# A change to a kernel

A Trainium2 kernel in Tile for eight cores. Each change is traced through the code before it is run; then its result is given, and at the end why.

## The inputs

From the reference program:

~~~python
D_MODEL = 1024
BATCH = 1
SEQ = 256
DEPTH = 1
RNN_WIDTH = 1024
RNN_BLOCKS = 16
RNN_BLOCK_DIM = RNN_WIDTH // RNN_BLOCKS
CONV_WIDTH = 4
LRU_C = 8.0
N_HEADS = 8
HEAD_DIM = 128
ATTN_WIDTH = N_HEADS * HEAD_DIM
ROPE_DIM = HEAD_DIM // 4
ROPE_THETA = 500000.0
MOBA_BLOCK = 256
MOBA_TOPK = 3
Q_CHUNK = 256
N_EXPERTS = 32
TOP_K = 4
D_EXPERT = 1024
SWIGLU_LIMIT = 7.0
SWIGLU_ALPHA = 1.702
EXPERT_ROWS = 256
EPS = 1e-6
NEG = -1e30
kernel_name = 'hybrid_rglru_moba_moe'
_drawn_inputs = setup_float32
def setup_float32(seed: int = 0) -> dict:
    key = jax.random.key(0)
    ks = jax.random.split(key, 21)
    f32 = jnp.float32
    def nrm(k, shape, scale):
        return jax.random.normal(k, shape, f32) * scale
    in_cols = 2 * RNN_WIDTH + 3 * ATTN_WIDTH + 2 * D_MODEL
    u = jax.random.uniform(ks[9], (DEPTH, RNN_WIDTH), f32, minval=0.9, maxval=0.999)
    s_lam = u ** (1.0 / LRU_C)
    return {
        'x': nrm(ks[0], (BATCH, SEQ, D_MODEL), 1.0),
        'norm_mix_g': 1.0 + nrm(ks[1], (DEPTH, D_MODEL), 0.02),
        'w_in': nrm(ks[2], (DEPTH, D_MODEL, in_cols), D_MODEL ** -0.5),
        'conv_w': nrm(ks[3], (DEPTH, CONV_WIDTH, RNN_WIDTH), CONV_WIDTH ** -0.5),
        'conv_b': nrm(ks[4], (DEPTH, RNN_WIDTH), 0.01),
        'lru_wx': nrm(ks[5], (DEPTH, RNN_BLOCKS, RNN_BLOCK_DIM, RNN_BLOCK_DIM), RNN_BLOCK_DIM ** -0.5),
        'lru_bx': nrm(ks[6], (DEPTH, RNN_WIDTH), 0.01),
        'lru_wa': nrm(ks[7], (DEPTH, RNN_BLOCKS, RNN_BLOCK_DIM, RNN_BLOCK_DIM), RNN_BLOCK_DIM ** -0.5),
        'lru_ba': nrm(ks[8], (DEPTH, RNN_WIDTH), 0.01),
        'lru_a_param': jnp.log(s_lam) - jnp.log1p(-s_lam),
        'w_proj_rnn': nrm(ks[10], (DEPTH, RNN_WIDTH, D_MODEL), RNN_WIDTH ** -0.5),
        'w_proj_attn': nrm(ks[11], (DEPTH, ATTN_WIDTH, D_MODEL), ATTN_WIDTH ** -0.5),
        'w_out': nrm(ks[12], (DEPTH, D_MODEL, D_MODEL), D_MODEL ** -0.5),
        'norm_ffn_g': 1.0 + nrm(ks[13], (DEPTH, D_MODEL), 0.02),
        'router_w': nrm(ks[14], (DEPTH, D_MODEL, N_EXPERTS), D_MODEL ** -0.5),
        'router_b': nrm(ks[15], (DEPTH, N_EXPERTS), 0.01),
        'expert_w_gu': nrm(ks[16], (DEPTH, N_EXPERTS, D_MODEL, 2 * D_EXPERT), D_MODEL ** -0.5),
        'expert_b_gu': nrm(ks[17], (DEPTH, N_EXPERTS, 2 * D_EXPERT), 0.01),
        'expert_w_down': nrm(ks[18], (DEPTH, N_EXPERTS, D_EXPERT, D_MODEL), D_EXPERT ** -0.5),
        'expert_b_down': nrm(ks[19], (DEPTH, N_EXPERTS, D_MODEL), 0.01),
        'norm_final_g': 1.0 + nrm(ks[20], (D_MODEL,), 0.02),
    }
def setup_float32(seed=0):
    import zlib
    import numpy as np
    out = dict(_drawn_inputs(seed))
    spreads = {}
    factors = {'lru_bx': 21.683,
     'lru_ba': 34.255,
     'expert_b_gu': 8.0,
     'expert_b_down': 8.0,
     'norm_final_g': 8.727,
     'router_b': 2.706}
    for name, (base, spread) in spreads.items():
        noise = np.random.default_rng([zlib.crc32(name.encode()), seed]).standard_normal(out[name].shape)
        drawn = base * np.exp(spread * noise) if base else spread * noise
        out[name] = __import__('jax').numpy.asarray(drawn.astype(out[name].dtype))
    for name, factor in factors.items():
        out[name] = (out[name] * factor).astype(out[name].dtype)
    return out
def setup_inputs():
    return {k: jnp.asarray(v).astype(jnp.bfloat16) for k, v in setup_float32(0).items()}
~~~

## The kernel

This version passes the check below. Parts that the changes do not touch are left out, as marked.

~~~python
import numpy as np
import ml_dtypes
import concourse.bass as bass
import concourse.tile as tile
from concourse import mybir
BF = mybir.dt.bfloat16
F32 = mybir.dt.float32
F16 = mybir.dt.float16
I32 = mybir.dt.int32
ALU = mybir.AluOpType
E = mybir.EngineType
# ... lines 12 to 18 stand in the diff
        "w_in": (None, None, C8),
        "conv_w": (None, None, C8),
        "conv_b": (None, C8),
        "lru_wx": (None, C8, None, None),
# ... lines 23 to 28 left out
        "expert_b_gu": (None, C8, None),
        "expert_w_down": (None, C8, None, None),
        "expert_b_down": (None, C8, None),
    }
def _consts():
    i = np.arange(128)
# ... lines 35 to 71 stand in the diff
    cs = np.zeros((32, 2, 256))
    for h in range(2):
        cs[16 * h:16 * h + 16, 0] = np.cos(ang).T
        cs[16 * h:16 * h + 16, 1] = np.sin(ang).T
    def pack(dd, dt):
        off, o = {}, 0
        for k, v in dd.items():
            off[k] = (o, o + v.shape[1])
# ... lines 80 to 91 stand in the diff
    V, S, T, P_, SP = nc.vector, nc.scalar, nc.tensor, nc.gpsimd, nc.sync
    x = ins["x"]
    X = mybir.AxisListType.X
    with (
        tc.sbuf_pool(name="cst", bufs=1) as cst,
        tc.sbuf_pool(name="keep", bufs=1) as keep,
        tc.sbuf_pool(name="ring", bufs=RING) as ring,
        tc.psum_pool(name="ps", bufs=8) as pp,
        tc.manual_schedule(engines={mybir.EngineType.PE, mybir.EngineType.DVE, mybir.EngineType.Activation}),
    ):
# ... lines 102 to 113 stand in the diff
        wgu, wdn = ins["expert_w_gu"], ins["expert_w_down"]
        prev = []
        def load_stream(dst, ap, back=2):
            d = SP.dma_start(out=dst, in_=ap)
            if len(prev) >= back:
                tc.add_manual_dep(
                    d.ins, prev[-back].ins.name,
                    mybir.DependencyInfo(mybir.DependencyClass.Sync, mybir.DependencyReason.DATA),
# ... lines 122 to 128 stand in the diff
            mhalf = cst.tile([128, 2], F32, name="mhalf")
            V.memset(mhalf[:], -0.5)
            def warm_pe(n, name):
                wp = psum([128, 512], name=name)
                for i in range(n):
                    T.matmul(wp[:], lhsT=ones[:], rhs=wz[:], start=(i == 0), stop=(i == n - 1))
            warm_pe(14, "warm0")
            x_sb = fr.tile([128, 2, 1024], BF, name="x_sb")
            for b in range(2):
                SP.dma_start(out=x_sb[:, b, :], in_=x[0, 128 * b:128 * b + 128, :])
            gmix = fr.tile([8, 128], BF, name="gmix")
            S.dma_start(out=gmix[:], in_=ins["norm_mix_g"][0].rearrange("(c p) -> c p", p=128))
            S.dma_start(out=ca[:], in_=ca_d[:, :])
            wi = fr.tile([128, 8, 896], BF, name="wi")
# ... lines 143 to 149 stand in the diff
            wpr = fr.tile([128, 8, 128], BF, name="wpr")
            wpa = fr.tile([128, 8, 128], BF, name="wpa")
            wo = fr.tile([128, 1024], BF, name="wo")
            SP.dma_start(out=wpr[:], in_=ins["w_proj_rnn"][0, :, bass.ds(pid * 128, 128)].rearrange("(k p) f -> p k f", p=128))
            SP.dma_start(out=wpa[:], in_=ins["w_proj_attn"][0, :, bass.ds(pid * 128, 128)].rearrange("(k p) f -> p k f", p=128))
            SP.dma_start(out=wo[:], in_=ins["w_out"][0])
            xL = keep.tile([128, 256], BF, name="xL")
# ... lines 157 to 171 stand in the diff
                    dst, src = late.pop(0)
                    SP.dma_start(out=dst, in_=src)
            wg, wd = {}, {}
            for e in range(4):
                for k in range(4):
                    t = ring.tile([128, 4096], BF, name="wt", tag="wt")
                    v = t[:].rearrange("p (k f) -> p k f", k=2)
                    src = wgu[0, e, 256 * k:256 * k + 256, :].rearrange("(k p) f -> p k f", p=128)
                    for i in range(2):
                        load_stream(v[:, i, :], src[:, i, :], back=3)
                        late_load()
                    wg[e, k] = v
                if e < 3:
                    for k in range(2):
                        t = ring.tile([128, 4096], BF, name="wt", tag="wt")
                        v = t[:].rearrange("p (k f) -> p k f", k=4)
                        src = wdn[0, e, 512 * k:512 * k + 512, :].rearrange("(k p) f -> p k f", p=128)
                        for i in range(2):
                            load_stream(v[:, 2 * i:2 * i + 2, :], src[:, 2 * i:2 * i + 2, :], back=3)
                            late_load()
                        wd[e, k] = v
                else:
                    src = wdn[0, e].rearrange("(k p) f -> p k f", p=128)
# ... lines 195 to 203 stand in the diff
            identh = cst.tile([128, 128], F16, name="identh")
            V.tensor_copy(identh[:], ident)
            rcw = fr.tile([128, 2], F32, name="rcw")
# ... lines 207 to 217 stand in the diff
            xn = fr.tile([128, 2, 1024], F16, name="xn")
            S.activation(xn[:, 1, 0:512], x_sb[:, 1, 0:512], ACTF.Copy, scale=rcol[:, 1:2])
# ... lines 220 to 226 stand in the diff
                    for b in range(2):
                        cc = 4 * h + c
                        T.transpose(tp[:, c, 128 * b:128 * b + 128], xn[:, b, 128 * cc:128 * cc + 128], identh[:])
                for c in range(4):
                    cc = 4 * h + c
                    if h == 0:
                        V.tensor_scalar(xg[:, cc, :], tp[:, c, :], gm_c[:, cc:cc + 1], None, op0=ALU.mult)
                    else:
                        S.activation(xg[:, cc, :], tp[:, c, :], ACTF.Copy, scale=gm_c[:, cc:cc + 1])
# ... lines 236 to 240 left out
            P_.dma_start(out=prow[8:12, :], in_=ins["conv_w"][0])
            P_.dma_start(out=prow[12:13, :], in_=ins["conv_b"][:, :])
            P_.dma_start(out=lws[:, 0, :], in_=ins["lru_wx"][0].rearrange("g i j -> (g i) j"))
# ... lines 244 to 259 left out
            with tc.collective(replica_groups=G8, shared_outs=[zr[:]], sems=1) as cc:
                inc = cc.remote_dma_broadcast_einops(zr[:], zs[:], remote_sem=cc.sems[0], rearrange="R P S F -> S P R F")
                cc.wait_inc(cc.sems[0], inc, acquire=[zr[:]])
            pps = psum([128, 32], BF, name="pps")
            T.transpose(pps[:], prow[:], ident[0:32, 0:32])
            par = keep.tile([128, 32], F32, name="par")
            V.tensor_copy(par[:], pps[:])
            cvd = fr.tile([128, 4, 128], BF, name="cvd")
            for t in range(4):
                V.tensor_scalar(cvd[:, t, :], ident, par[:, 8 + t:9 + t], None, op0=ALU.mult)
# ... lines 270 to 272 left out
            S.activation(c1[:, 0:1], par[:, 15:16], ACTF.Softplus, scale=-1.0)
            V.tensor_scalar(c1[:, 1:2], c1[:, 0:1], -2.0, None, op0=ALU.mult)
            V.tensor_scalar(c1[:, 0:1], c1[:, 0:1], -4.0, None, op0=ALU.mult)
            for g in range(2):
# ... lines 277 to 288 stand in the diff
            def Z(j):
                return zrf[:, bass.ds(((j + ((pid + (j + 1)) >> 3)) & 7) * 256, 256)]
            rx = fr.tile([128, 256], F16, name="rx")
            V.tensor_copy(rx[:], Z(0))
            qk = fr.tile([128, 2, 256], F16, name="qk")
            S.activation(qk[:, 0, :], Z(2), ACTF.Copy)
            S.activation(qk[:, 1, :], Z(3), ACTF.Copy)
            tm = fr.tile([128, 2, 256], F32, name="tm")
            S.activation(tm[:, 0, :], Z(5), ACTF.Tanh, scale=0.5)
            S.activation(tm[:, 1, :], Z(6), ACTF.Tanh, scale=0.5)
            vt = fr.tile([128, 256], F16, name="vt")
# ... lines 300 to 302 left out
            cps = psum([128, 256], name="cps")
            for s_ in range(4):
                T.matmul(cps[:, s_:256], lhsT=cvd[:, 3 - s_, :], rhs=rx[:, 0:256 - s_], start=(s_ == 0), stop=(s_ == 3))
# ... lines 306 to 312 stand in the diff
            vps = psum([128, 2, 128], F16, name="vps")
            for b in range(2):
                T.transpose(vps[:, b, :], vt[:, 128 * b:128 * b + 128], identh[:])
            csv = cs[:].rearrange("p (a t) -> p a t", a=2)
            rt = fr.tile([32, 2, 256], F16, name="rt")
            rt2 = fr.tile([32, 2, 256], F16, name="rt2")
            V.tensor_tensor(rt2[:], qk[0:32, :, :], csv[:, 0:1, :].broadcast_to([32, 2, 256]), op=ALU.mult)
            V.tensor_tensor(rt[:], prp[:].rearrange("p (a t) -> p a t", a=2), csv[:, 1:2, :].broadcast_to([32, 2, 256]), op=ALU.mult)
            V.tensor_tensor(qk[0:32, :, :], rt[:], rt2[:], op=ALU.add)
# ... lines 322 to 325 left out
            S.activation(ta[:], gps[:, 1, :], ACTF.Tanh, bias=hb[:, 1:2], scale=0.5)
            S.activation(tl[:], ta[:], ACTF.Tanh, bias=c1[:, 1:2], scale=c1[:, 1:2])
            S.activation(tx[:], gps[:, 0, :], ACTF.Tanh, bias=hb[:, 0:1], scale=0.5)
            S.activation(av[:], ta[:], ACTF.Exp, bias=c1[:, 0:1], scale=c1[:, 0:1])
# ... lines 330 to 352 left out
            sq = fr.tile([128, 256], F32, name="sq")
# ... lines 354 to 359 left out
            V.scalar_tensor_tensor(tx[:], av[:], 1.0, tx[:], op0=ALU.add, op1=ALU.mult)
            V.scalar_tensor_tensor(tg[:], tg[:], 1.0, gg[:], op0=ALU.add, op1=ALU.mult)
# ... lines 362 to 369 left out
            V.tensor_tensor(tx[:], tx[:], sq[:], op=ALU.mult)
            hs = ta
            V.tensor_tensor_scan(hs[:], av[:], tx[:], initial=0.0, op0=ALU.mult, op1=ALU.add)
            ub = fr.tile([128, 256], F16, name="ub")
            V.scalar_tensor_tensor(ub[:], hs[:], 0.5, tg[:], op0=ALU.mult, op1=ALU.mult)
            op_ = psum([128, 256], name="op_")
            T.matmul(op_[:], lhsT=vb[:, 0, :], rhs=pT[:, 0, :], start=True, stop=False)
# ... lines 377 to 383 stand in the diff
                i2 = cc.remote_dma_broadcast_einops(oall[:], obf[:], remote_sem=cc.sems[1], repeat="R p f -> S p R f")
                cc.wait_inc(cc.sems[0], i1, acquire=[uall[:]])
                cc.wait_inc(cc.sems[1], i2, acquire=[oall[:]])
            warm_pe(9, "warm1")
            yp = [psum([128, 256], name=f"yp{i}") for i in range(2)]
            for c in range(8):
                T.matmul(yp[0][:], lhsT=wpr[:, c, :], rhs=uall[:, c, :], start=(c == 0), stop=(c == 7))
            V.scalar_tensor_tensor(tm[:, 0, :], tm[:, 0, :], 1.0, yp[0][:], op0=ALU.add, op1=ALU.mult)
# ... lines 392 to 397 stand in the diff
                            tm[:, 1, :].rearrange("c (r b p) -> c r b p", b=2, p=16), op=ALU.add)
            for b in range(2):
                for h in range(2):
                    op2 = psum([128, 512], name="op2")
                    T.matmul(op2[:], lhsT=mx[:, b, :, :].rearrange("c r p -> c (r p)"), rhs=wo[:, 512 * h:512 * h + 512], start=True, stop=True)
                    if h == 0:
                        V.tensor_scalar(ob[:, b, 0:512], op2[:], 0.5, None, op0=ALU.mult)
                    else:
                        S.activation(ob[:, b, 512:1024], op2[:], ACTF.Copy, scale=0.5)
            rec = keep.tile([128, 2, 1024], F16, name="rec")
            with tc.collective(replica_groups=G8, shared_outs=[rec[:]], sems=1) as cc:
                inc = cc.remote_dma_broadcast_einops(
# ... lines 410 to 417 stand in the diff
            x2 = psum([128, 256], name="x2")
            T.matmul(x2[:], lhsT=ident, rhs=xL[:], start=True, stop=False)
            xt = psum([128, 8, 32], name="xt")
            for c in range(8):
                T.matmul(xt[:, c, :], lhsT=xL[:, 128 * (c % 2):128 * (c % 2) + 128], rhs=rqv[:, c // 2, :], start=(c == 0), stop=False)
            for q2 in range(2):
                for j in range(4):
                    q = 2 * (j % 2) + q2
                    T.matmul(x2[32 * j:32 * j + 32, :], lhsT=selq[:, q2, :], rhs=rec[:, j // 2, 256 * q:256 * q + 256],
                             start=False, stop=(q2 == 1))
            for c in range(8):
                for b in range(2):
                    T.matmul(xt[:, c, 16 * b:16 * b + 16], lhsT=rec[:, b, 128 * c:128 * c + 128], rhs=selq[:, 0, 0:16],
# ... lines 431 to 433 left out
            S.activation(jk[:], x2[:], ACTF.Square, accum_out=r2[:, 0:1])
# ... lines 435 to 461 left out
            with tc.collective(replica_groups=G8, shared_outs=[hn[:]], sems=1) as cc:
                inc = 0
                for b in range(2):
                    inc += cc.remote_dma_broadcast_einops(
                        hn[:, b, :, :].rearrange("p q f -> p (q f)"), pay[64 * b:64 * b + 64, :],
                        remote_sem=cc.sems[0], repeat="R (q p) f -> S (R p) (q f)", sizes={"q": 4})
                cc.wait_inc(cc.sems[0], inc, acquire=[hn[:]])
        with tc.sbuf_pool(name="moe", bufs=1) as mo, tc.sbuf_pool(name="moe2", bufs=2) as mo2:
            y_ovf = mo.tile([128, 2, 2, 512], BF, name="y_ovf")
            P_.memset(y_ovf[:], 0.0)
            oh = CE("oh").rearrange("p (a e s) -> p a e s", a=2, e=4)
            gl = mo.tile([128, 2, 4], F32, name="gl")
            V.tensor_copy(gl[:], hn[:, :, 0, bass.ds(pid * 4 + 256, 4)])
            mk = mo.tile([128, 2, 4], BF, name="mk")
            V.tensor_scalar(mk[:], gl[:], 0.0, None, op0=ALU.is_gt)
            pos = psum([128, 2, 4], name="pos")
# ... lines 478 to 480 left out
            cnt = psum([1, 4], name="cnt")
            for b in range(2):
                T.matmul(cnt[:], lhsT=ones[:, 0:1], rhs=mk[:, b, :], start=(b == 0), stop=(b == 1))
            glv = gl[:].rearrange("p b e -> p (b e)")
            p1 = mo.tile([128, 8], F32, name="p1")
            V.scalar_tensor_tensor(p1[:], pos[:].rearrange("p b e -> p (b e)"), 1.0, mk[:].rearrange("p b e -> p (b e)"), op0=ALU.add, op1=ALU.mult)
# ... lines 487 to 493 stand in the diff
                    for i in range(2):
                        c = 2 * c2 + i
                        for b in range(2):
                            T.matmul(xp[:, i, :], lhsT=hn[:, b, c // 2, 128 * (c % 2):128 * (c % 2) + 128],
                                     rhs=Pm[:, 4 * b:4 * b + 4, :].rearrange("p e s -> p (e s)"), start=(b == 0), stop=(b == 1))
                    if c2 % 2 == 0:
                        V.tensor_tensor(xe[:, 2 * c2:2 * c2 + 2, :], xp[:],
                                        par[:, 16 + 2 * c2:18 + 2 * c2].unsqueeze(2).broadcast_to([128, 2, 4 * CAP]), op=ALU.mult)
                    else:
                        for i in range(2):
                            c = 2 * c2 + i
                            S.activation(xe[:, c, :], xp[:, i, :], ACTF.Copy, scale=par[:, 16 + c:17 + c])
                Gm = mo.tile([128, 8, 2, CAP], BF, name=pref + "Gm")
                for d in range(2):
                    V.tensor_tensor(Gm[:, :, d, :], Pm[:], glv.unsqueeze(2).broadcast_to([128, 8, CAP]), op=ALU.mult)
                return Gm, xe
            def gates_t(Gm, pref):
                gtp = psum([2 * CAP, 8, 128], BF, name="gtp")
                for i in range(8):
                    T.transpose(gtp[:, i, :], Gm[:, i, :, :].rearrange("p d s -> p (d s)"), ident)
                GT = mo.tile([2 * CAP, 8, 128], BF, name=pref + "GT")
                V.tensor_copy(GT[:], gtp[:])
# ... lines 516 to 530 stand in the diff
            def gu_part(e, k0, k1):
                if k0 == 0:
                    gus[e] = [psum([128, 8, CAP], name=f"gu{i}") for i in range(2)]
                    for f in range(16):
                        T.matmul(gus[e][f // 8][:, f % 8, :], lhsT=bgu[:, 128 * f:128 * f + 128], rhs=oh[:, 0, e, :], start=(f % 8 == 0), stop=False)
                gu = gus[e]
                for k in range(k0, k1):
                    w = wg[e, k // 2]
                    for f in range(16):
                        T.matmul(gu[f // 8][:, f % 8, :], lhsT=w[:, k % 2, 128 * f:128 * f + 128],
                                 rhs=xe[:, k, CAP * e:CAP * e + CAP], start=False, stop=(k == 7 and f % 8 == 7))
                if k1 == 8:
                    acts[e] = act_fn(gu[0][:], gu[1][:], 8, "m")
            def down(e):
# ... lines 545 to 551 stand in the diff
                        T.matmul(dp[64 * h:64 * h + 64, :], lhsT=act[:, k, :], rhs=w[:, k % 4, 512 * h:512 * h + 512], start=False, stop=(k == 7))
                ys = mo.tile([128, 512], BF, name=f"ys{e}")
                S.activation(ys[:], dp[:], ACTF.Copy, scale=0.5)
                yss[e] = ys
            cm = mo.tile([1, 4], F32, name="cm")
            ci = mo.tile([1, 2], I32, name="ci")
            V.tensor_reduce(cm[:, 0:1], cnt[:], axis=X, op=ALU.max)
            V.tensor_scalar(cm[:, 1:2], cm[:, 0:1], float(CAP), None, op0=ALU.is_gt)
            for k in range(2, 256 // CAP):
                V.scalar_tensor_tensor(cm[:, 1:2], cm[:, 0:1], float(CAP * k), cm[:, 1:2], op0=ALU.is_gt, op1=ALU.add)
            V.tensor_copy(ci[:, 0:1], cm[:, 1:2])
            gu_part(0, 0, 8)
            GT = gates_t(Gm, "m")
            gu_part(1, 0, 8)
            down(0)
            gu_part(2, 0, 8)
            down(1)
            rounds = nc.values_load(ci[0:1, 0:1], min_val=0, max_val=256 // CAP - 1)
            p1o = mo.tile([128, 8], F32, name="p1o")
            V.tensor_copy(p1o[:], p1[:])
            with tc.If(rounds > 0):
                with tc.For_i(0, rounds):
                    V.tensor_scalar(p1o[:], p1o[:], -float(CAP), None, op0=ALU.add)
                    Po, xo = dispatch(p1o, "o")
                    Go = gates_t(Po, "o")
# ... lines 577 to 583 stand in the diff
                        Goe = mo.tile([128, 2, 128], BF, name="Goe")
# ... lines 585 to 591 stand in the diff
                            for a in range(2):
                                lo = 1024 * a + 256 * fh
                                P_.dma_start(out=wfg[:, :, a, :], in_=wgu[0, bass.ds(ev, 1), :, lo:lo + 256].rearrange("o (k p) f -> p (o k) f", p=128))
                            P_.dma_start(out=wfd[:], in_=wdn[0, bass.ds(ev, 1), 256 * fh:256 * fh + 256, :].rearrange("o (k p) f -> p (o k) f", p=128))
                            go = psum([128, 2, 2, CAP], name="go")
                            for f in range(4):
                                lo = 1024 * (f // 2) + 256 * fh + 128 * (f % 2)
                                T.matmul(go[:, f // 2, f % 2, :], lhsT=bgu[:, lo:lo + 128], rhs=ohe[:, 0, :], start=(f == 0), stop=False)
# ... lines 600 to 604 left out
                            for k in range(2):
                                for h in range(2):
                                    T.matmul(dp[64 * h:64 * h + 64, :], lhsT=act[:, k, :], rhs=wfd[:, k, 512 * h:512 * h + 512],
                                             start=False, stop=(fh == 3 and k == 1))
                        yso = mo.tile([128, 512], BF, name="yso")
                        V.tensor_scalar(yso[:], dp[:], 0.5, None, op0=ALU.mult)
                        for b in range(2):
                            for h in range(2):
# ... lines 613 to 673 stand in the diff
            S.activation(jk2[:], fp[:], ACTF.Square, accum_out=fs[:, 0:1])
            fsp = psum([128, 1], name="fsp")
            T.matmul(fsp[:], lhsT=m4q[:], rhs=fs[:, 0:1], start=True, stop=True)
            V.tensor_scalar(fs[:, 1:2], fsp[:], 1.0 / 1024, 1e-6, op0=ALU.mult, op1=ALU.add)
# ... lines 678 to 687 stand in the diff
~~~

## The check

Each version is built for the chip and then run in the instruction-level simulator with its race detector on. The run must end, and the outputs must be finite and agree with the reference within bounds. A version can fail by a data race, a semaphore race, a deadlock, NaN or inf, wrong values, a read of memory that it has not written, or a refusal by the build. The simulator fills memory that was never written with NaN and refuses most reads of bytes that still belong to an earlier tile. Tile gives a tile its slot at its first write; tiles of one tag take their slots in the order in which the code first writes them, while other ready work may be reordered; a deadlock over slots is found when the kernel is built. The race detector takes semaphore waits and drains, with what follows from them, as order. Queue order serves between TensorE's matmuls and transposes, except in the row-tile case below; on another engine it does not order a compute instruction's write after an earlier compute instruction's read, whatever the distance. It also counts as data races, when nothing orders them, two engines on one PSUM bank and 32-partition quadrant, reads included; two matmuls from different row tiles of one tiling mode into one bank and quadrant; and two Pool instructions in which different Q7 cores both read or both write the same 16 partitions, the cores being counted from each operand's start partition. A wait on an engine's compute instruction covers its earlier compute instructions. Most reads of SBUF or PSUM bytes last written under another tensor's name are refused, padding included.

## Change 1, to the kernel above

~~~diff
--- before.py
+++ after.py
@@ -12,7 +12,7 @@
 ACTF = mybir.ActivationFunctionType
 G8 = [list(range(8))]
 CAP = 64
-RING = 13
+RING = 14
 C8 = ("core_a", "core_b", "hbm")
 def input_shard_spec():
     return {
@@ -35,37 +35,14 @@
     a = {}
     a["ident"] = np.eye(128)
     a["mask"] = np.where(i[None, :] <= i[:, None], 0.0, -1e30)
-    b_, q_, p_ = i // 64, (i % 64) // 16, i % 16
-    d = {}
-    d["m4"] = ((b_[:, None] == b_[None]) & (p_[:, None] == p_[None])).astype(float)
-    sq = np.zeros((128, 2, 32))
-    for k in range(2):
-        sq[i, k, 16 * k + p_] = 1.0
-    d["selq"] = sq.reshape(128, 64)
-    rq = np.zeros((128, 4, 32))
-    rq[i, q_, 16 * b_ + p_] = 1.0
-    d["rq"] = rq.reshape(128, 128)
-    rep = np.zeros((128, 128))
-    rep[16 * b_ + p_, i] = 1.0
-    d["rep"] = rep
-    m_ = 32 * q_ + 16 * b_ + p_
-    perm = np.zeros((128, 128))
-    perm[i, m_] = 1.0
-    d["perm"] = perm
-    d["m4q"] = (i[:, None] % 32 == i[None] % 32).astype(float)
-    d["iota"] = np.broadcast_to(np.arange(1, CAP + 1)[None], (128, CAP))
-    rp = np.zeros((128, 32))
-    for m in range(16):
-        rp[m + 16, m] = -1.0
-        rp[m, m + 16] = 1.0
-    d["rope"] = rp
     e = {}
-    oh = np.zeros((4, 2, 4, CAP))
+    oh = np.zeros((5, 2, 4, CAP))
+    oh[4, 0] = 1.0
     for k in range(4):
         oh[k, 0, k] = 1.0
         oh[k, 1, k] = 2.0
-    e["oh"] = oh.reshape(4, 8 * CAP)
-    e["qx"] = (np.arange(4)[:, None] == i[None] // 32).astype(float)
+    e["oh"] = oh.reshape(5, 8 * CAP)
+    e["qx"] = (np.arange(5)[:, None] == i[None] // 32).astype(float)
     inv = 500000.0 ** (-np.arange(16, dtype=np.float32) * (2.0 / 32))
     ang = np.arange(256, dtype=np.float32)[:, None] * inv[None].astype(np.float32)
     ang = ang.astype(np.float32).astype(np.float64)
@@ -80,12 +57,16 @@
             o += v.shape[1]
         return np.concatenate(list(dd.values()), axis=1).astype(dt), off
     bf = ml_dtypes.bfloat16
-    return pack(a, bf), pack(d, bf), pack(e, bf), cs.reshape(32, 512).astype(np.float16)
+    row = np.zeros((1, 2048))
+    row[0, 1024:] = 1.0
+    io = np.arange(1, CAP + 1)[None].astype(bf)
+    return pack(a, bf), pack(e, bf), cs.reshape(32, 512).astype(np.float16), row.astype(bf), io
 def kernel(tc, ins, outs):
     nc = tc.nc
-    (ca_np, cao), (cd_np, cdo), (ce_np, ceo), cs_np = _consts()
+    (ca_np, cao), (ce_np, ceo), cs_np, row_np, io_np = _consts()
     ca_d = nc.inline_tensor(ca_np, name="kconst_a")
-    cd_d = nc.inline_tensor(cd_np, name="kconst_d")
+    row_d = nc.inline_tensor(row_np, name="kconst_row")
+    io_d = nc.inline_tensor(io_np, name="kconst_io")
     ce_d = nc.inline_tensor(ce_np, name="kconst_e")
     cs_d = nc.inline_tensor(cs_np, name="kconst_cs")
     out = outs[0]
@@ -102,12 +83,10 @@
         def psum(shape, dt=F32, name="ps"):
             return pp.tile(shape, dt, name=name, tag="b")
         ca = cst.tile([128, ca_np.shape[1]], BF, name="ca")
-        cd = cst.tile([128, cd_np.shape[1]], BF, name="cd")
-        ce = cst.tile([4, ce_np.shape[1]], BF, name="ce")
+        iot = cst.tile([128, CAP], BF, name="iot")
+        ce = cst.tile([5, ce_np.shape[1]], BF, name="ce")
         def CA(k):
             return ca[:, cao[k][0]:cao[k][1]]
-        def CD(k, p=128):
-            return cd[0:p, cdo[k][0]:cdo[k][1]]
         def CE(k):
             return ce[:, ceo[k][0]:ceo[k][1]]
         ident = CA("ident")
@@ -122,7 +101,7 @@
                     reason="throttle")
             prev.append(d)
         with tc.sbuf_pool(name="front", bufs=1) as fr:
-            wz = fr.tile([128, 512], BF, name="wz")
+            wz = cst.tile([128, 512], BF, name="wz")
             V.memset(wz[:], 0.0)
             ones = cst.tile([128, 128], BF, name="ones")
             V.memset(ones[:], 1.0)
@@ -143,7 +122,6 @@
             w_in = ins["w_in"][0].rearrange("(k p) f -> p k f", p=128)
             for lo, hi in ((0, 256), (256, 512), (512, 896)):
                 SP.dma_start(out=wi[:, :, lo:hi], in_=w_in[:, :, lo:hi])
-            SP.dma_start(out=cd[:], in_=cd_d[:, :])
             cs = fr.tile([32, 512], F16, name="cs")
             SP.dma_start(out=cs[:], in_=cs_d[:, :])
             pid = nc.partition_id()
@@ -157,15 +135,17 @@
             rw_b = fr.tile([128, 8, 32], BF, name="rw_b")
             rb_bc = fr.tile([128, 32], BF, name="rb_bc")
             gf4 = keep.tile([4, 256], BF, name="gf4")
-            bgu = keep.tile([4, 2048], BF, name="bgu")
+            bgu = keep.tile([5, 2048], BF, name="bgu")
             bdn = keep.tile([4, 1024], BF, name="bdn")
             xm = x[0, bass.ds(pid * 32, 32), :].rearrange("(b p) (q f) -> b q p f", b=2, q=4)
             late = [(xL[64 * b + 16 * q:64 * b + 16 * q + 16, :], xm[b, q]) for b in range(2) for q in range(4)]
             late += [(rw_b[:], ins["router_w"][0].rearrange("(k p) e -> p k e", p=128)),
                      (rb_bc[:], ins["router_b"][0:1, :].broadcast_to([128, 32])),
                      (ce[:], ce_d[:, :]),
+                     (iot[:], io_d[0:1, :].broadcast_to([128, CAP])),
+                     (bgu[4:5, :], row_d[:, :]),
                      (gf4[:], ins["norm_final_g"].rearrange("(q f) -> q f", q=4)),
-                     (bgu[:], ins["expert_b_gu"][0]),
+                     (bgu[0:4, :], ins["expert_b_gu"][0]),
                      (bdn[:], ins["expert_b_down"][0])]
             def late_load():
                 if late:
@@ -195,9 +175,12 @@
                     for h in range(2):
                         t = ring.tile([128, 4096], BF, name="wt", tag="wt")
                         v = t[:].rearrange("p (k f) -> p k f", k=8)
-                        parts = ((0, 4), (4, 8)) if h == 0 else ((0, 4), (4, 6), (6, 8))
-                        for i, (lo, hi) in enumerate(parts):
-                            load_stream(v[:, lo:hi, :], src[:, lo:hi, 512 * h:512 * h + 512], back=3 + (i if h else 0))
+                        if h == 0:
+                            for lo in (0, 4):
+                                load_stream(v[:, lo:lo + 4, :], src[:, lo:lo + 4, 0:512], back=3)
+                        else:
+                            for i, lo in enumerate((512, 768)):
+                                load_stream(v[:, :, lo - 512:lo - 256], src[:, :, lo:lo + 256], back=3)
                         wd[e, h] = v
             zs = fr.tile([128, 8, 256], F16, name="zs")
             V.memset(zs[:], 0.0)
@@ -207,11 +190,12 @@
             gps_ = psum([128, 8], BF, name="gmp")
             T.transpose(gps_[:], gmix[:], ident[0:8, 0:8])
             gm_c = fr.tile([128, 8], F32, name="gm_c")
-            ob = fr.tile([128, 2, 1024], F16, name="ob")
+            xg = fr.tile([128, 8, 256], F16, name="xg")
+            junk = xg[:].rearrange("p (b c) t -> p b (c t)", b=2)
             ss = fr.tile([128, 2], F32, name="ss")
             S.activation(rcw[:], mhalf[:], ACTF.Tanh)
-            S.activation(ob[:, 0, :], x_sb[:, 0, :], ACTF.Square, accum_out=ss[:, 0:1])
-            V.scalar_tensor_tensor(ob[:, 1, :], x_sb[:, 1, :], 1.0, x_sb[:, 1, :], op0=ALU.mult, op1=ALU.mult, accum_out=ss[:, 1:2])
+            S.activation(junk[:, 0, :], x_sb[:, 0, :], ACTF.Square, accum_out=ss[:, 0:1])
+            V.scalar_tensor_tensor(junk[:, 1, :], x_sb[:, 1, :], 1.0, x_sb[:, 1, :], op0=ALU.mult, op1=ALU.mult, accum_out=ss[:, 1:2])
             rcol = fr.tile([128, 4], F32, name="rcol")
             V.tensor_scalar(rcol[:, 2:4], ss[:], 1.0 / 1024, 1e-6, op0=ALU.mult, op1=ALU.add)
             P_.tensor_tensor(rcol[:, 0:2], rcol[:, 2:4], mhalf[:], op=ALU.pow)
@@ -220,7 +204,6 @@
             V.tensor_scalar(xn[:, 0, :], x_sb[:, 0, :], rcol[:, 0:1], None, op0=ALU.mult)
             V.tensor_scalar(xn[:, 1, 512:1024], x_sb[:, 1, 512:1024], rcol[:, 1:2], None, op0=ALU.mult)
             V.tensor_copy(gm_c[:], gps_[:])
-            xg = fr.tile([128, 8, 256], F16, name="xg")
             for h in range(2):
                 tp = psum([128, 4, 256], F16, name="tp")
                 for c in range(4):
@@ -277,12 +260,30 @@
                 V.tensor_copy(lw[64 * g:64 * g + 64, :, 64 * g:64 * g + 64], lws[64 * g:64 * g + 64, :, :])
             triu = cst.tile([128, 128], BF, name="triu")
             V.tensor_scalar(triu[:], CA("mask"), 0.0, None, op0=ALU.is_lt)
+            rope = cst.tile([32, 32], BF, name="rope")
+            V.tensor_scalar(rope[:, 0:16], ident[0:32, 16:32], -1.0, None, op0=ALU.mult)
+            V.tensor_copy(rope[:, 16:32], ident[0:32, 0:16])
+            idL = ident.rearrange("k (b q p) -> k b q p", b=2, q=4)
+            red = cst.tile([128, 80], F32, name="red")
+            V.tensor_reduce(red[:, 0:32].rearrange("k (b p) -> k b p", b=2), idL.rearrange("k b q p -> k b p q"), axis=X, op=ALU.add)
+            V.tensor_reduce(red[:, 32:64], ident.rearrange("k (q t) -> k t q", q=4), axis=X, op=ALU.add)
+            V.tensor_reduce(red[:, 64:80], ident.rearrange("k (r p) -> k p r", p=16), axis=X, op=ALU.add)
             m4f = cst.tile([128, 128], F32, name="m4f")
-            V.tensor_copy(m4f[:], CD("m4"))
+            V.tensor_copy(m4f[:].rearrange("k (b q p) -> k b q p", b=2, q=4),
+                          red[:, 0:32].rearrange("k (b p) -> k b p", b=2).unsqueeze(2).broadcast_to([128, 2, 4, 16]))
+            m4q = cst.tile([128, 128], F32, name="m4q")
+            V.tensor_copy(m4q[:].rearrange("k (q t) -> k q t", q=4), red[:, 32:64].unsqueeze(1).broadcast_to([128, 4, 32]))
+            selq = cst.tile([128, 2, 32], BF, name="selq")
+            V.memset(selq[:], 0.0)
+            for k in range(2):
+                V.tensor_copy(selq[:, k, 16 * k:16 * k + 16], red[:, 64:80])
+            perm = cst.tile([128, 128], BF, name="perm")
+            V.tensor_copy(perm[:].rearrange("k (q b p) -> k q b p", q=4, b=2), idL.rearrange("k b q p -> k q b p"))
+            rqv = cst.tile([128, 4, 32], BF, name="rqv")
+            V.tensor_copy(rqv[:].rearrange("k q (b p) -> k q b p", b=2), idL.rearrange("k b q p -> k q b p"))
             repf = cst.tile([32, 128], F32, name="repf")
-            V.tensor_copy(repf[:], CD("rep", 32))
-            m4q = cst.tile([128, 128], F32, name="m4q")
-            V.tensor_copy(m4q[:], CD("m4q"))
+            V.tensor_copy(repf[:].rearrange("k (b q p) -> k b q p", b=2, q=4),
+                          ident[0:32, 0:32].rearrange("k (b p) -> k b p", b=2).unsqueeze(2).broadcast_to([32, 2, 4, 16]))
             warm = fr.tile([128, 2], F32, name="warm")
             S.activation(warm[:], mhalf[:], ACTF.Tanh)
             zrf = zr[:].rearrange("p s t -> p (s t)")
@@ -306,7 +307,7 @@
             xcb = fr.tile([128, 256], F16, name="xcb")
             V.tensor_scalar(xcb[:], cps[:], par[:, 12:13], None, op0=ALU.add)
             prp = psum([32, 512], name="prp")
-            T.matmul(prp[:], lhsT=CD("rope", 32), rhs=qk[0:32, :, :].rearrange("p a t -> p (a t)"), start=True, stop=True)
+            T.matmul(prp[:], lhsT=rope[:], rhs=qk[0:32, :, :].rearrange("p a t -> p (a t)"), start=True, stop=True)
             gps = psum([128, 2, 256], name="gps")
             for i in (1, 0):
                 T.matmul(gps[:, i, :], lhsT=lw[:, i, :], rhs=xcb[:], start=(i == 1), stop=(i == 0))
@@ -377,7 +378,7 @@
             T.matmul(op_[:, 128:256], lhsT=vb[:, 1, :], rhs=pT[:, 1, 128:256], start=False, stop=True)
             obf = fr.tile([128, 256], F16, name="obf")
             S.activation(obf[:], op_[:], ACTF.Copy)
-            uall = fr.tile([128, 8, 256], F16, name="uall")
+            uall = xg
             oall = fr.tile([128, 8, 256], F16, name="oall")
             with tc.collective(replica_groups=G8, shared_outs=[uall[:], oall[:]], sems=2) as cc:
                 i1 = cc.remote_dma_broadcast_einops(uall[:], ub[:], remote_sem=cc.sems[0], repeat="R p f -> S p R f")
@@ -392,6 +393,7 @@
             for c in range(8):
                 T.matmul(yp[1][:], lhsT=wpa[:, c, :], rhs=oall[:, c, :], start=(c == 0), stop=(c == 7))
             V.scalar_tensor_tensor(tm[:, 1, :], tm[:, 1, :], 1.0, yp[1][:], op0=ALU.add, op1=ALU.mult)
+            ob = xn
             mx = fr.tile([128, 2, 8, 16], F16, name="mx")
             V.tensor_tensor(mx[:].rearrange("c b r p -> c r b p"),
                             tm[:, 0, :].rearrange("c (r b p) -> c r b p", b=2, p=16),
@@ -410,8 +412,6 @@
                     rec[:].rearrange("p b f -> p (b f)"), ob[:].rearrange("p b f -> p (b f)"),
                     remote_sem=cc.sems[0], rearrange="R (S p) f -> S (R p) f")
                 cc.wait_inc(cc.sems[0], inc, acquire=[rec[:]])
-            selq = CD("selq").rearrange("p (a m) -> p a m", a=2)
-            rqv = CD("rq").rearrange("p (q m) -> p q m", q=4)
             warm_pe(9, "warm2")
             rw = fr.tile([128, 8, 32], F32, name="rw")
             V.tensor_copy(rw[:], rw_b[:])
@@ -487,7 +487,7 @@
             def dispatch(p1t, pref):
                 Pm = mo.tile([128, 8, CAP], BF, name=pref + "Pm")
                 V.tensor_tensor(Pm[:], p1t[:].unsqueeze(2).broadcast_to([128, 8, CAP]),
-                                CD("iota").unsqueeze(1).broadcast_to([128, 8, CAP]), op=ALU.is_equal)
+                                iot[:].unsqueeze(1).broadcast_to([128, 8, CAP]), op=ALU.is_equal)
                 xe = mo.tile([128, 8, 4 * CAP], F16, name=pref + "xe")
                 for c2 in range(4):
                     xp = psum([128, 2, 4 * CAP], name="xp")
@@ -516,15 +516,16 @@
                 return GT
             def act_fn(gu0, gu1, n, pref):
                 pl = mo2 if pref == "m" else mo
-                glu = pl.tile([128, n, CAP], F32, name=pref + "glu")
-                V.tensor_scalar(glu[:], gu0, 7.0, None, op0=ALU.min)
-                th = pl.tile([128, n, CAP], F32, name=pref + "th")
+                glu = pl.tile([128, n, CAP], F16, name=pref + "glu")
+                V.tensor_scalar(glu[:], gu0, 7.0, -60000.0, op0=ALU.min, op1=ALU.max)
+                th = pl.tile([128, n, CAP], F16, name=pref + "th")
                 S.activation(th[:], glu[:], ACTF.Tanh, scale=0.851)
-                lin = pl.tile([128, n, CAP], F32, name=pref + "lin")
-                V.tensor_scalar(lin[:], gu1, -7.0, 7.0, op0=ALU.max, op1=ALU.min)
-                V.scalar_tensor_tensor(lin[:], lin[:], 1.0, glu[:], op0=ALU.add, op1=ALU.mult)
+                lin = pl.tile([128, n, CAP], F16, name=pref + "lin")
+                V.tensor_scalar(lin[:], gu1, -6.0, 8.0, op0=ALU.max, op1=ALU.min)
+                V.tensor_scalar(th[:], th[:], 1.0, None, op0=ALU.add)
+                V.tensor_tensor(lin[:], lin[:], th[:], op=ALU.mult)
                 act = pl.tile([128, n, CAP], F16, name=pref + "act")
-                V.scalar_tensor_tensor(act[:], th[:], 1.0, lin[:], op0=ALU.add, op1=ALU.mult)
+                V.tensor_tensor(act[:], lin[:], glu[:], op=ALU.mult)
                 return act
             Gm, xe = dispatch(p1, "m")
             gus, acts, yss = {}, {}, {}
@@ -545,7 +546,7 @@
                 act = acts[e]
                 dp = psum([128, 512], name="dp")
                 for h in range(2):
-                    T.matmul(dp[64 * h:64 * h + 64, :], lhsT=oh[:, 1, e, :], rhs=bdn[:, 512 * h:512 * h + 512], start=True, stop=False)
+                    T.matmul(dp[64 * h:64 * h + 64, :], lhsT=oh[0:4, 1, e, :], rhs=bdn[:, 512 * h:512 * h + 512], start=True, stop=False)
                 for k in range(8):
                     w = wd[e, k // 4]
                     for h in range(2):
@@ -577,7 +578,7 @@
                     Gov = Go[:].rearrange("p (b e) t -> p b (e t)", b=2)
                     ohv = CE("oh").rearrange("p (a s) -> p a s", a=2)
                     with tc.For_i(0, 4) as ev:
-                        ohe = mo.tile([4, 2, CAP], BF, name="ohe")
+                        ohe = mo.tile([5, 2, CAP], BF, name="ohe")
                         V.tensor_copy(ohe[:], ohv[:, :, bass.ds(ev * CAP, CAP)])
                         xoe = mo.tile([128, 8, CAP], F16, name="xoe")
                         V.tensor_copy(xoe[:], xo[:, :, bass.ds(ev * CAP, CAP)])
@@ -585,7 +586,7 @@
                         V.tensor_copy(Goe[:], Gov[:, :, bass.ds(ev * 128, 128)])
                         dp = psum([128, 512], name="dpo")
                         for h in range(2):
-                            T.matmul(dp[64 * h:64 * h + 64, :], lhsT=ohe[:, 1, :], rhs=bdn[:, 512 * h:512 * h + 512], start=True, stop=False)
+                            T.matmul(dp[64 * h:64 * h + 64, :], lhsT=ohe[0:4, 1, :], rhs=bdn[:, 512 * h:512 * h + 512], start=True, stop=False)
                         for fh in range(4):
                             wfg = mo.tile([128, 8, 2, 256], BF, name="wfg")
                             wfd = mo.tile([128, 2, 1024], BF, name="wfd")
@@ -613,61 +614,90 @@
                                 yo = psum([128, 512], name="yo")
                                 T.matmul(yo[:], lhsT=Goe[64 * h:64 * h + 64, b, :], rhs=yso[64 * h:64 * h + 64, :], start=True, stop=True)
                                 V.tensor_tensor(y_ovf[:, b, h, :], yo[:], y_ovf[:, b, h, :], op=ALU.add)
-            gu_part(3, 0, 4)
             down(2)
-            yacc = [[psum([128, 512], name=f"ya{b}{h}") for h in range(2)] for b in range(2)]
-            for b in range(2):
-                for h in range(2):
-                    T.matmul(yacc[b][h][:], lhsT=ident, rhs=y_ovf[:, b, h, :], start=True, stop=False)
+            PIECES = ((0, 512, False), (512, 256, True), (768, 256, False))
+            yacc = []
+            for lo, w, one in PIECES:
+                if one:
+                    t = psum([128, 2, w], name=f"ya{lo}")
+                    yacc.append([t[:, 0, :], t[:, 1, :]])
+                else:
+                    yacc.append([psum([128, w], name=f"ya{lo}{b}")[:] for b in range(2)])
+            for i, (lo, w, one) in enumerate(PIECES):
+                h, o = lo // 512, lo % 512
+                for b in range(2):
+                    T.matmul(yacc[i][b], lhsT=ident, rhs=y_ovf[:, b, h, o:o + w], start=(b == 0 or not one), stop=False)
             for e in range(3):
                 for b in range(2):
-                    for h in range(2):
-                        T.matmul(yacc[b][h][:], lhsT=GT[64 * h:64 * h + 64, 4 * b + e, :], rhs=yss[e][64 * h:64 * h + 64, :], start=False, stop=False)
-            gu_part(3, 4, 8)
+                    for i, (lo, w, one) in enumerate(PIECES):
+                        h, o = lo // 512, lo % 512
+                        T.matmul(yacc[i][b], lhsT=GT[64 * h:64 * h + 64, 4 * b + e, :], rhs=yss[e][64 * h:64 * h + 64, o:o + w], start=False, stop=False)
+            gu_part(3, 0, 8)
+            warm_pe(6, "warm4")
             rec2 = []
-            for h in range(2):
-                dps = [psum([128, 256], name=f"dpl{i}") for i in range(2)]
-                ys = mo.tile([128, 512], BF, name=f"yl{h}")
-                for i in range(2):
-                    lo = 512 * h + 256 * i
-                    T.matmul(dps[i][0:64, :], lhsT=oh[:, 1, 3, :], rhs=bdn[:, lo:lo + 256], start=True, stop=False)
-                for k in range(0, 8, 2):
-                    for i in range(2):
-                        for kk in (k, k + 1):
-                            T.matmul(dps[i][64 * (kk % 2):64 * (kk % 2) + 64, :], lhsT=acts[3][:, kk, :], rhs=wd[3, h][:, kk, 256 * i:256 * i + 256],
-                                     start=(kk == 1), stop=(kk >= 6))
-                V.tensor_scalar(ys[:, 0:256], dps[0][:], 0.5, None, op0=ALU.mult)
-                S.activation(ys[:, 256:512], dps[1][:], ACTF.Copy, scale=0.5)
-                yb = mo.tile([128, 2, 512], BF, name=f"yb{h}")
+            lastys = {}
+            def last_down(i, k0, k1):
+                lo, w, one = PIECES[i]
+                if k0 == 0:
+                    lastys[i] = psum([128, w], name="dpl")
+                    T.matmul(lastys[i][0:64, :], lhsT=oh[0:4, 1, 3, :], rhs=bdn[:, lo:lo + w], start=True, stop=False)
+                for k in range(k0, k1):
+                    T.matmul(lastys[i][64 * (k % 2):64 * (k % 2) + 64, :], lhsT=acts[3][:, k, :], rhs=wd[3, lo // 512][:, k, lo % 512:lo % 512 + w],
+                             start=(k == 1), stop=(k >= 6))
+            def last_evac(i):
+                lo, w, one = PIECES[i]
+                ys = mo.tile([128, w], BF, name=f"yl{i}")
+                if i == 1:
+                    S.activation(ys[:], lastys[i][:], ACTF.Copy, scale=0.5)
+                else:
+                    V.tensor_scalar(ys[:], lastys[i][:], 0.5, None, op0=ALU.mult)
+                return ys
+            def last_out(i, ys):
+                lo, w, one = PIECES[i]
+                yb = mo.tile([128, 2, w], BF, name=f"yb{i}")
                 for b in range(2):
-                    T.matmul(yacc[b][h][:], lhsT=GT[:, 4 * b + 3, :], rhs=ys[:], start=False, stop=True)
-                V.tensor_copy(yb[:, 0, :], yacc[0][h][:])
-                S.activation(yb[:, 1, :], yacc[1][h][:], ACTF.Copy)
-                rc = mo.tile([128, 2, 512], BF, name=f"rc{h}")
-                rec2.append((yb, rc))
-            with tc.collective(replica_groups=G8, shared_outs=[r[1][:] for r in rec2], sems=2) as cc:
+                    T.matmul(yacc[i][b], lhsT=GT[:, 4 * b + 3, :], rhs=ys[:], start=False, stop=(b == 1 or not one))
+                if one:
+                    V.tensor_copy(yb[:, 0, :], yacc[i][0])
+                    V.tensor_copy(yb[:, 1, :], yacc[i][1])
+                else:
+                    V.tensor_copy(yb[:, 0, :], yacc[i][0])
+                    S.activation(yb[:, 1, :], yacc[i][1], ACTF.Copy)
+                rec2.append((yb, mo.tile([128, 2, w], BF, name=f"rc{i}")))
+            last_down(0, 0, 8)
+            y0 = last_evac(0)
+            last_down(1, 0, 4)
+            last_out(0, y0)
+            last_down(1, 4, 8)
+            y1 = last_evac(1)
+            last_down(2, 0, 4)
+            last_out(1, y1)
+            last_down(2, 4, 8)
+            y2 = last_evac(2)
+            last_out(2, y2)
+            with tc.collective(replica_groups=G8, shared_outs=[r[1][:] for r in rec2], sems=3) as cc:
                 incs = []
-                for h in range(2):
-                    yb, rc = rec2[h]
+                for i in range(3):
+                    yb, rc = rec2[i]
                     incs.append(cc.remote_dma_broadcast_einops(
                         rc[:].rearrange("p b f -> p (b f)"), yb[:].rearrange("p b f -> p (b f)"),
-                        remote_sem=cc.sems[h], rearrange="R (S p) f -> S (R p) f"))
-                for h in range(2):
-                    cc.wait_inc(cc.sems[h], incs[h], acquire=[rec2[h][1][:]])
+                        remote_sem=cc.sems[i], rearrange="R (S p) f -> S (R p) f"))
+                for i in range(3):
+                    cc.wait_inc(cc.sems[i], incs[i], acquire=[rec2[i][1][:]])
             gfp = psum([128, 256], name="gfp")
-            T.matmul(gfp[:], lhsT=CE("qx"), rhs=gf4[:], start=True, stop=True)
+            T.matmul(gfp[:], lhsT=CE("qx")[0:4, :], rhs=gf4[:], start=True, stop=True)
             gf = mo.tile([128, 256], F32, name="gf")
             S.activation(gf[:], gfp[:], ACTF.Copy)
             fp = psum([128, 256], name="fp")
-            T.matmul(fp[:], lhsT=CD("perm"), rhs=xL[:], start=True, stop=False)
+            T.matmul(fp[:], lhsT=perm[:], rhs=xL[:], start=True, stop=False)
             for b in range(2):
                 for q in range(4):
                     T.matmul(fp[32 * q:32 * q + 32, :], lhsT=selq[:, b, :], rhs=rec[:, b, 256 * q:256 * q + 256], start=False, stop=False)
-            for h in range(2):
+            for i, (lo, w, one) in enumerate(PIECES):
                 for b in range(2):
-                    for q2 in range(2):
-                        q = 2 * h + q2
-                        T.matmul(fp[32 * q:32 * q + 32, :], lhsT=selq[:, b, :], rhs=rec2[h][1][:, b, 256 * q2:256 * q2 + 256],
+                    for q2 in range(w // 256):
+                        q = lo // 256 + q2
+                        T.matmul(fp[32 * q:32 * q + 32, :], lhsT=selq[:, b, :], rhs=rec2[i][1][:, b, 256 * q2:256 * q2 + 256],
                                  start=False, stop=(b == 1))
             jk2 = mo.tile([128, 256], BF, name="jk2")
             fs = mo.tile([128, 4], F32, name="fs")
@@ -678,10 +708,12 @@
             P_.tensor_tensor(fs[:, 2:3], fs[:, 1:2], mhalf[:, 0:1], op=ALU.pow)
             fo = mo.tile([128, 256], BF, name="fo")
             V.scalar_tensor_tensor(fo[:], fp[:], fs[:, 2:3], gf[:], op0=ALU.mult, op1=ALU.mult)
-            fall = mo.tile([128, 8, 256], BF, name="fall")
-            with tc.collective(replica_groups=G8, shared_outs=[fall[:]], sems=1) as cc:
-                inc = cc.remote_dma_broadcast_einops(fall[:], fo[:], remote_sem=cc.sems[0], repeat="R p f -> S p R f")
-                cc.wait_inc(cc.sems[0], inc, acquire=[fall[:]])
             ov = out[0].rearrange("(r t) (q f) -> q t r f", t=32, q=4)
+            fall = [mo.tile([64, 8, 256], BF, name=f"fall{h}") for h in range(2)]
+            with tc.collective(replica_groups=G8, shared_outs=[f[:] for f in fall], sems=2) as cc:
+                incs = [cc.remote_dma_broadcast_einops(fall[h][:], fo[64 * h:64 * h + 64, :], remote_sem=cc.sems[h], repeat="R p f -> S p R f")
+                        for h in range(2)]
+                for h in range(2):
+                    cc.wait_inc(cc.sems[h], incs[h], acquire=[fall[h][:]])
             for q in range(4):
-                (SP if q % 2 == 0 else S).dma_start(out=ov[q], in_=fall[32 * q:32 * q + 32, :, :])
+                (SP if q % 2 == 0 else S).dma_start(out=ov[q], in_=fall[q // 2][32 * (q % 2):32 * (q % 2) + 32, :, :])
~~~

### Trace

1. Hunks in the diff's order.
- `RING` 13 to 14: tag `wt`, 8192 B per slot.
- `_consts`: pack `d` removed; `oh` and `qx` get a fifth row; `row` and `io` are new.
- `kernel` setup: `cd` replaced by `iot`; `ce` has 5 rows; `wz` moves to `cst`; `bgu` has 5 rows; `late` grows from 14 to 16 entries.
- `wd[3,1]` is loaded by column halves.
- `junk` is a view of `xg`; `uall = xg`; `ob = xn`.
- `rope`, `red`, `m4f`, `m4q`, `selq`, `perm`, `rqv`, `repf` are built on VectorE from `ident`.
- `act_fn` in F16 with moved clamps; `oh[0:4,1,...]`, `ohe` with 5 rows.
- Tail: `PIECES`, five `yacc` banks, `gu_part(3, 0, 8)`, `warm4`, `last_*`, a collective with 3 sems, two `fall` tiles.

2. Ring. Experts 0 to 2 take 6 tiles each and expert 3 takes 6, so 24. With 14 slots, tiles 0 to 13 are free at once, giving 28 loads and 28 `late_load()` calls, so all 16 late entries are issued before the first stall. Tile 14 waits for a tile of expert 0, released by `gu_part(0, 0, 8)`, which needs only tiles 0 to 3 and front data. Tile 18 needs five releases and tile 23 ten. `gu_part(0)`, `gu_part(1)`, `down(0)`, all ahead of `gu_part(3)`, give 4 + 4 + 2. No cycle. The split of `wd[3,1]` covers columns 512:768 and 768:1024 into 0:256 and 256:512, all eight k.

3. Space while `front` is open: ring +8192; `front` loses `wz` 1024, `uall` 4096, `ob` 4096. `cst` gains `wz` 1024, `iot` 128, `rope` 64, `red` 320, `selq` 128, `perm` 256, `rqv` 256 and loses `cd` 800 columns, 1600 B: +576. Net 8192 - 9216 + 576 = -448. No growth there.

4. Space in the moe phase. Ring 114688. `cst` about 6304. `keep`: `xL` 512, `gf4` 512, `bgu` 4096, `bdn` 2048, `par` 128, `rec` 4096, `hn` about 4608 from its indices, total 16000. `mo`:
- `y_ovf` and small tiles: 4192.
- Main dispatch and `GT`: 9216.
- Overflow dispatch and `GT`: 9216.
- `ys0..2`: 3072.
- Overflow activations: 1024.
- `ohe`, `xoe`, `Goe`: 1792.
- `wfg`, `wfd`, `yso`: 13312.
- `yl`, `yb`, `rc`: 10240.
- `gf`, `jk2`, `fs`, `fo`: 2080.
- Two `fall` tiles of 4096: 8192.
- Scalars: 96.

These sum to 62432. `mo2` holds four 1024 B tiles twice, 8192. Total 207616. The Trainium skill's SBUF page gives 224 KiB less 16 KiB of scratch, about 208 KiB, leaving about 5,200 B. The left-out lines may add a small tile, so this is near but fits on the printed lines.

5. Do the generated constants equal the old ones? Index i = 64b + 16q + p. `red[:, 0:32]` sums `ident` over q, so it is 1 at (b,p) of row k; broadcast over q it is old `m4`. `red[:, 32:64]` is k%32 == t; repeated four times it is `m4q`. `red[:, 64:80]` is k%16 == p; placed at columns 16k of `selq[:, k, :]` after a memset it is old `selq`. `perm[k, (q b p)] = ident[k, (b q p)]` puts row i's one at 32q+16b+p, as before. `rqv[k, q, (b p)]` likewise. `repf[k, (b q p)]` is 1 where k = 16b+p. `rope[:, 0:16]` is -1 at k = m+16, and `rope[:, 16:32]` is 1 at k = m. All match, and the reductions write F32, so no low-precision sum arises. Every view has at most three free dimensions.

6. Who writes `iot` and `bgu` before reading? `iot` by a broadcast DMA from `io_d`; `bgu[0:4, :]` and `bgu[4:5, :]` by two DMAs under the same tile name. The contraction `bgu[:, ...]` with `oh[:, 0, e, :]` is 5 by 5. Row 4 of `oh` is one for a=0 in all e, and `row` is one at 1024:2048, so only the linear half gains 1. The overflow matmul uses `ohe[:, 0, :]`, 5 rows too. `bdn` has 4 rows and its partners are sliced `[0:4]`; `CE("qx")[0:4, :]` matches `gf4`.

7. `act_fn`: clip(u,-7,7)+1 equals clip(u+1,-6,8), so the moved bounds are right. The product (1+tanh)·lin·glu is the old one. In F16 the largest is 16·7 = 112; the floor of -60000 keeps glu finite. The F16 rounding of tanh near -1, about 2.4e-4, is small next to bf16 outputs. The in-place `th` write follows the ScalarE write through a tracked dependency.

8. Aliases. `junk[:, 0, :]` is written by ScalarE and `xg[:, 0:4]` later by VectorE, a write after write across engines on one tile, which Tile orders. The name stays that of `xg`, so no foreign bytes are read.

9. Could a peer write `uall` while this core still reads `xg`? `shared_outs=[uall[:], oall[:]]` names it, and a collective has ready signals that peers wait for, so earlier local readers are covered. Independently, `ub` on a peer descends from `zr`, which needs every core's `zs`, derived from this core's `xg` reads. Ordered both ways. `ob = xn` is a local write after the `xn` transposes; it is then a DMA source only, tracked.

10. PSUM count in the tail. `yacc` takes 2 + 1 + 2 = 5 banks, `gu` 2, `warm4` 1: eight. `dpl` 0 takes a bank when `warm4`, which has no reader, is done or when `act_fn` has read `gu`. At that point `act_fn` depends on nothing later. `dpl` 1 and 2 each have further freed banks. No slot cycle. `warm4` reads `wz`, now in `cst`, and `ones`, also `cst`, so the closed `front` pool is not touched.

11. Piece 1 holds two b halves of 256 F32 in one 2 KiB bank. b=0 has start=True, which clears the bank's bits; b=1 has start=False and finds clear bits, so it overwrites, by the Trainium skill's PSUM page (`first_mm` only on the first matmul, disjoint columns). No other start hits that bank before its reads. The only partial row tile writing it is h=1 (`GT[64:128]`), since lo=512; piece 0 gets only h=0. No two row tiles of one mode meet in one bank. Both reads are on VectorE after the b=1 stop, and Tile's bank tracking orders them against TensorE.

12. `last_down`: the bias starts partitions 0:64, k=0 adds, k=1 starts 64:128, further k add in pairs; the full-K product with duplicated `GT` sums both halves. `yss[e][64h.., o:o+w]` picks o=0, 0, 256 for the three pieces. Final: piece 0 gives q 0,1, piece 1 q 2, piece 2 q 3, and `rec2` is appended in that order. Each of `sems[0..2]` has its own increment count and wait.

13. `fall[h]` takes `fo[64h:64h+64]` by DMA, so moving to partition 0 is legal; output q reads `fall[q // 2]` rows 32(q%2), which is row 32q of `fo`. Correct, and each tile has its own semaphore and acquire.

14. Weighing. The riskiest new access is the remote write into `xg` as `uall`, closed by `shared_outs=[uall[:], oall[:]]` together with the earlier `zr` exchange. Next is the shared bank of piece 1, closed by `start=(b == 0 or not one)`, then the space margin of step 4. No fault follows from the printed lines; the forecast is a pass.

Verdict before the run: it passes the check (chance of passing: 86 in 100).

### Result

The version passed the check.

## Why change 1 passed

A near version deadlocked:

~~~text
concourse.bass_interp.DeadlockException: Deadlock detected!
Tile wt_224 (needed by I-225, InstDMACopy from kernel.py::96) is waiting for a slot of tag 'wt' (without tag= or offset=, a tile's tag is its name) of pool 'ring' (bufs=14); all of that tag's slots are held by wt_166, wt_171, wt_176, wt_181, wt_186, wt_191, wt_196, wt_201, wt_206, wt_209, wt_212, wt_215, wt_218, wt_221.
If the tiles on a line above must be live at the same time, raise bufs= for their tag or give some of them another tag.
Core 0, ins I-228, InstDMACopy from kernel.py::96 deadlocked waiting for instruction I-225, InstDMACopy from kernel.py::96 to start in instruction I-228
[cut]
~~~

From that version to this one:

~~~diff
--- before.py
+++ after.py
@@ -102,5 +102,5 @@
             prev.append(d)
         with tc.sbuf_pool(name="front", bufs=1) as fr:
-            wz = fr.tile([128, 512], BF, name="wz")
+            wz = cst.tile([128, 512], BF, name="wz")
             V.memset(wz[:], 0.0)
             ones = cst.tile([128, 128], BF, name="ones")
~~~

The weak place is the new call `warm_pe(6, "warm4")`. It stands after the `front` block has closed, and it reads `wz` through `rhs=wz[:]`. The line that keeps it safe is `wz = cst.tile([128, 512], BF, name="wz")`, since `cst` stays open for the whole kernel.

The near version differs only in `wz = fr.tile(...)`. There `wz` stays live until `warm4`, which follows `gu_part(3, 0, 8)` in the code, and PE is among the engines of `tc.manual_schedule`. Step 4's sizes leave less than 7 KiB beside the later pools, and `wi` alone takes 14336 B of `front`, so `moe` and `moe2` must reuse bytes of `front`. A tile of `moe` then waits for `warm4`, while `warm4` stands behind matmuls that need such tiles: `gu_part` reads `xe`, a `mo` tile.

The message shows the far end of that cycle. `wt_224` waits for a slot and 14 `wt` tiles hold all of them, because the expert matmuls that would release them do not run; I-228 then waits for I-225. The message does not name `wz`; the single differing line ties it. That a tile gets its slot at its first write, and that a slot cycle is found at build, are the check's rules.

In the kernel before the change the printed calls, `warm0` to `warm2`, all stand inside `front`, so `wz` in `fr` did no harm there.

On a chip. No chip run of this version is shown, and a pass in the simulator leaves that open.

The trace in hindsight. The forecast was right. Step 10 decided it: "`warm4` reads `wz`, now in `cst`" is the exact line in which the near version differs, though the step did not say that the alternative is a deadlock, and step 14 ranked other risks above it. Step 2 is false where it says `gu_part(0, 0, 8)` "needs only tiles 0 to 3 and front data": its matmul takes `rhs=xe[:, k, CAP * e:CAP * e + CAP]`, and `xe` is a `mo` tile. That dependency is how a late reader of `wz` can starve the ring. The release count of 4 + 4 + 2 holds. Step 4 left open whether left-out lines add tiles; the pass settles that the space suffices.

To carry over. When a change adds a use of a helper after a pool's block has closed, check which pool owns each tile the helper reads: a late read of a closed pool's tile can hold bytes that later pools need and so starve a ring that depends on them.
